# A change to a kernel

A Trainium2 kernel in Tile for eight cores. Each change is traced through the code before it is run; then its result is given, and at the end why.

## The inputs

From the reference program:

~~~python
D_MODEL = 1024
BATCH = 1
SEQ = 256
DEPTH = 2
GRID_W = 64
CTX_LEN = 256
HEAD_DIM = 64
D_MIX = D_MODEL
CONV_CH = D_MIX // 4
NA_HEADS = (3 * D_MIX // 8) // HEAD_DIM
NA_DIM = NA_HEADS * HEAD_DIM
SW_HEADS = (D_MIX - CONV_CH - NA_DIM) // HEAD_DIM
SW_KV_HEADS = 2
SW_DIM = SW_HEADS * HEAD_DIM
SW_KV_DIM = SW_KV_HEADS * HEAD_DIM
CONV_WIDTH = 3
NA_WIN_R = 8
NA_WIN_C = 16
NA_QB = 16
NA_KB = NA_QB + NA_WIN_C
SW_RADIUS = 128
SW_BLOCK = 128
ROPE_THETA = 10000.0
D_FF = 2816
N_EXPERTS = 8
TOP_K = 2
D_FF_EXPERT = 3584
N_DENSE = (DEPTH + 1) // 2
N_MOE = DEPTH // 2
EPS = 1e-6
NEG_INF = -1e30
Q_SPLITS = [CONV_CH, 2 * CONV_CH, 3 * CONV_CH, 3 * CONV_CH + NA_DIM]
KV_OFF = 3 * CONV_CH + NA_DIM + SW_DIM
KV_SPLITS = [NA_DIM, 2 * NA_DIM, 2 * NA_DIM + SW_KV_DIM]
KV_WIDTH = 2 * NA_DIM + 2 * SW_KV_DIM
D_IN = KV_OFF + KV_WIDTH
kernel_name = "hybrid_ctxprefix_conv_natten_swa_moe"
_drawn_inputs = setup_float32
def setup_float32(seed: int = 0) -> dict:
    key = jax.random.key(0)
    ks = iter(jax.random.split(key, 24))
    def nrm(shape, scale):
        return jax.random.normal(next(ks), shape, jnp.float32) * scale
    return {
        'x': nrm((BATCH, SEQ, D_MODEL), 1.0),
        'c': nrm((BATCH, D_MODEL), 1.0),
        'ctx': nrm((BATCH, CTX_LEN, D_MODEL), 1.0),
        'c_ctx': nrm((D_MODEL,), 1.0),
        'w_ada': nrm((DEPTH, D_MODEL, 6 * D_MODEL), 0.5 * D_MODEL ** -0.5),
        'b_ada': nrm((DEPTH, 6 * D_MODEL), 0.02),
        'g_norm1': 1.0 + nrm((DEPTH, D_MODEL), 0.02),
        'g_norm2': 1.0 + nrm((DEPTH, D_MODEL), 0.02),
        'w_in': nrm((DEPTH, D_MODEL, D_IN), D_MODEL ** -0.5),
        'conv_w': nrm((DEPTH, CONV_WIDTH, CONV_CH), CONV_WIDTH ** -0.5),
        'na_rpb': nrm((DEPTH, NA_HEADS, 2 * NA_WIN_R - 1, 2 * NA_WIN_C - 1), 0.1),
        'sw_sink': nrm((DEPTH, SW_HEADS), 0.5),
        'g_mix': 1.0 + nrm((DEPTH, D_MIX), 0.02),
        'w_out': nrm((DEPTH, D_MIX, D_MODEL), D_MIX ** -0.5),
        'ffn_w_gate': nrm((N_DENSE, D_MODEL, D_FF), D_MODEL ** -0.5),
        'ffn_w_up': nrm((N_DENSE, D_MODEL, D_FF), D_MODEL ** -0.5),
        'ffn_w_down': nrm((N_DENSE, D_FF, D_MODEL), D_FF ** -0.5),
        'w_router': nrm((N_MOE, D_MODEL, N_EXPERTS), D_MODEL ** -0.5),
        'moe_w_gate': nrm((N_MOE, N_EXPERTS, D_MODEL, D_FF_EXPERT), D_MODEL ** -0.5),
        'moe_w_up': nrm((N_MOE, N_EXPERTS, D_MODEL, D_FF_EXPERT), D_MODEL ** -0.5),
        'moe_w_down': nrm((N_MOE, N_EXPERTS, D_FF_EXPERT, D_MODEL), D_FF_EXPERT ** -0.5),
        'g_final': 1.0 + nrm((D_MODEL,), 0.02),
    }
def setup_float32(seed=0):
    import zlib
    import numpy as np
    out = dict(_drawn_inputs(seed))
    spreads = {}
    factors = {'g_norm1': 3.727,
     'g_norm2': 3.225,
     'na_rpb': 8.0,
     'sw_sink': 8.0,
     'g_mix': 4.162,
     'g_final': 2.737}
    for name, (base, spread) in spreads.items():
        noise = np.random.default_rng([zlib.crc32(name.encode()), seed]).standard_normal(out[name].shape)
        drawn = base * np.exp(spread * noise) if base else spread * noise
        out[name] = __import__('jax').numpy.asarray(drawn.astype(out[name].dtype))
    for name, factor in factors.items():
        out[name] = (out[name] * factor).astype(out[name].dtype)
    return out
def setup_inputs():
    return {k: jnp.asarray(v).astype(jnp.bfloat16) for k, v in setup_float32(0).items()}
~~~

## The kernel

This version passes the check below. Parts that the changes do not touch are left out, as marked.

~~~python
import numpy as np
import ml_dtypes
import concourse.bass as bass
from concourse import mybir
from contextlib import ExitStack
BF = mybir.dt.bfloat16
F16 = mybir.dt.float16
F32 = mybir.dt.float32
I16 = mybir.dt.int16
I32 = mybir.dt.int32
U32 = mybir.dt.uint32
ALU = mybir.AluOpType
# ... lines 13 to 76 left out
def kernel(tc, ins, outs):
    nc = tc.nc
    V, S, G, T, Q = nc.vector, nc.scalar, nc.gpsimd, nc.tensor, nc.sync
# ... lines 80 to 84 left out
    with ExitStack() as es:
        cp = es.enter_context(tc.sbuf_pool(name="const", bufs=1))
        wk = es.enter_context(tc.sbuf_pool(name="work", bufs=2))
# ... lines 88 to 100 left out
            return wk.tile(shape, dt, name=name, tag="ring", bufs=NW)
        la = wk.tile([128, 10240], I16, name="la", tag="la", bufs=1)
# ... lines 103 to 154 left out
        NT = 3
        wd3 = [cp.tile([128, 1024], BF, name=f"wd3{i}") for i in range(NT)]
        bias_pad = [la_tile(512, BF) for _ in range(3)]
        for t_ in bias_pad:
            V.memset(t_[:, 256:512], 0.0)
        ucv = [cp.tile([32, 258], F16, name=f"ucv{st}") for st in range(2)]
        for st in range(2):
            V.memset(ucv[st][:], 0.0)
        wbank = ps("w", 1)
        def dummy(n):
            for _ in range(n):
                T.matmul(wbank[:], lhsT=zb[:, 0:128], rhs=zb[:], start=True, stop=True)
# ... lines 167 to 177 left out
        V.tensor_tensor(out=cact[:], in0=cex[:], in1=ccb[:], op=ALU.mult)
# ... lines 179 to 181 left out
        def load_rpb(l, eng, after=None):
# ... lines 183 to 196 left out
        def load_win(l):
# ... lines 198 to 207 left out
            yield
            ld(WQ, 64, 768 + p * 192 + s * 128, 1472)
            ld(WQ + 64, 64, 832 + p * 192, 1472)
            yield
# ... lines 212 to 215 left out
            yield
# ... lines 217 to 222 left out
        next(w0)
        Q.dma_start(out=xt[1][:], in_=ins["ctx"][0].rearrange("(t p) f -> p t f", p=128))
        next(w0)
        Q.dma_start(out=tab, in_=d_tab[bass.ds(a, 1)].rearrange("o p c -> p (o c)"))
        Q.dma_start(out=mask2[:], in_=d_mask[bass.ds((a * 2 + s).with_bounds(min_val=0, max_val=3), 1)].rearrange("o p (u t) -> p (o u) t", u=2))
        next(w0)
        n_coll = [0]
        def gather(dst, src, rearrange=False):
            n_coll[0] += 1
            with tc.high_priority(), tc.collective(replica_groups=RG, shared_outs=[dst], sems=1, stream=f"s{n_coll[0]}") as cc:
                (r,) = cc.sems
                if rearrange:
                    inc = cc.remote_dma_broadcast_einops(dst, src, remote_sem=r, rearrange="R p S f -> S p R f")
                else:
                    inc = cc.remote_dma_broadcast_einops(dst, src, remote_sem=r, repeat="R p f -> S p R f")
# ... lines 238 to 245 left out
        def ada_gather(pt, n):
            src = wk.tile([128, 2 * n], F32, name="adasrc", tag="adasrc", bufs=1)
            hold["adasrc"] = V.tensor_copy(src[:], pt[:, 0:2 * n])
# ... lines 249 to 251 left out
        def ada_recv(l, lo, hi, dst):
            n = hi - lo
            red = wk.tile([128, n, 2], F32, name="adared", tag="adared", bufs=1)
            V.tensor_reduce(red[:].rearrange("p n t -> p (n t)"), dst[:].rearrange("p r c -> p c r"), axis=AX.X, op=ALU.add)
            V.tensor_tensor(out=ada[l][:, lo:hi, :], in0=red[:],
                            in1=badaT[:, 48 * l + lo:48 * l + hi].unsqueeze(2).to_broadcast([128, n, 2]), op=ALU.add)
        hold = {}
        dummy(2)
# ... lines 260 to 262 left out
        load_rpb(0, G, hold["adasrc"])
# ... lines 264 to 281 left out
        G.tensor_scalar(nsink[:], in0=sinkb[:], scalar1=fsk, scalar2=osk, op0=ALU.mult, op1=ALU.add)
        G.tensor_scalar_mul(nsink[:], nsink[:], -1.0)
        dcw = cp.tile([32, 2, 3, 32], BF, name="dcw")
        for l in range(2):
            for w in range(3):
                G.tensor_scalar(dcw[:, l, w, :], in0=identb[0:32, 0:32], scalar1=cwf[:, l, w:w + 1], scalar2=None, op0=ALU.mult)
# ... lines 288 to 295 left out
        xres = {st: cp.tile([128, 256], F32, name=f"xres{st}") for st in range(2)}
# ... lines 297 to 304 left out
        def sumsq_v(st):
            V.tensor_tensor_reduce(out=junk2, in0=xt[st][:, 0, :], in1=xt[st][:, 0, :], scale=1.0, scalar=0.0, op0=ALU.mult, op1=ALU.add, accum_out=ssx[:, st, 0:1])
        def sumsq_s(st):
            S.activation(junk, xt[st][:, 1, :], ACT.Square, accum_out=ssx[:, st, 1:2])
        def first_diag(st):
            r, _ = rstd(ssx[:, st, :], 2, 1.0 / 1024, f"f{st}")
# ... lines 311 to 313 left out
            for t in range(2):
                V.scalar_tensor_tensor(d[:, t, 1, :], in0=ident[:], scalar=r[:, t:t + 1], in1=d[:, t, 0, :], op0=ALU.mult, op1=ALU.subtract)
            return d
        def transposes(st, d):
            xTp[st] = [mm() for _ in range(4)]
# ... lines 319 to 322 left out
        def modulate_first(st, on_act=(1, 3, 5, 7)):
            yi = wk.tile([128, 8, 260], I16, name="yfirst", tag=f"yall{st}", bufs=1)
            y = yi[:].bitcast(F16)
            for k in range(8):
# ... lines 327 to 329 left out
                else:
                    V.tensor_scalar(y[:, k, 0:256], in0=src, scalar1=aall[:, k, st:st + 1], scalar2=ada[0][:, k, st:st + 1], op0=ALU.mult, op1=ALU.add)
            yy[st] = y
        def own_residual(st):
# ... lines 334 to 336 left out
            V.tensor_copy(xres[st][:], pt[:, 0:256])
# ... lines 338 to 350 left out
        def norm_cols(st, yai, nm):
            ssum = wk.tile([128, 2], F32, name="ssum", tag="ssum", bufs=2)
            V.tensor_reduce(ssum[:], yai[:, :, 256:260].bitcast(F32).rearrange("p r c -> p c r"), axis=AX.X, op=ALU.add)
            ln = wk.tile([128, 2], F32, name="ln" + nm, tag="rst_l", bufs=3)
            S.activation(ln[:], ssum[:], ACT.Ln, scale=1.0 / 1024, bias=epst[:])
            r = wk.tile([128, 2], F32, name="r" + nm, tag="rst_r2", bufs=4)
            S.activation(r[:], ln[:], ACT.Exp, scale=-0.5)
            rcol[st] = r
            return split(r[:], 2, "n")
# ... lines 360 to 367 left out
        def shift_cols(l, j, parts, name):
# ... lines 369 to 373 left out
            for i0, i1 in ((i, j_) for i, j_ in spans([M for _, _, M in parts])):
# ... lines 375 to 377 left out
        def spans(sizes):
            i = 0
            while i < len(sizes):
# ... lines 381 to 383 left out
                yield i, j
# ... lines 385 to 388 left out
        def make_bias(l):
            for u, half in ((0, 0), (1, 1), (2, 0)):
                pt = pst()
                T.matmul(pt[:, 0:256], lhsT=rev, rhs=rpf[l, u][:].rearrange("p r c -> p (r c)"), start=True, stop=True)
                V.scalar_tensor_tensor(bias[l, u][:, 0:256], in0=pt[:, 0:256], scalar=f8, in1=mask2[:, half, :], op0=ALU.mult, op1=ALU.add)
# ... lines 394 to 409 left out
        def put_v(l, st, pv):
            if l == 0:
                S.copy(vv[l][:, 2 * st:2 * st + 2, :], pv[:, 0:256].rearrange("p (t c) -> p t c", t=2))
            else:
                for t in range(2):
                    V.scalar_tensor_tensor(vv[l][:, 2 * st + t, :], in0=pv[:, t * 128:(t + 1) * 128], scalar=rcol[st][:, t:t + 1], in1=bc["v"][:, st, :], op0=ALU.mult, op1=ALU.add)
        def rope_in(l, pt):
# ... lines 417 to 419 left out
            else:
                V.tensor_tensor(out=q16[:], in0=pt[:, 0:256], in1=Rb[0][:], op=ALU.mult)
# ... lines 422 to 426 left out
        def rope_sum(q16, pr, outs_, cols=None):
            t1 = wk.tile([128, 256], F32, name="rt1", tag="rt1", bufs=1)
            t2 = wk.tile([128, 256], F32, name="rt2", tag="rt2", bufs=1)
            if cols is None:
                V.tensor_tensor(out=t1[:], in0=q16[:], in1=cos, op=ALU.mult)
                V.tensor_tensor(out=t2[:], in0=pr[:, 0:256], in1=sin, op=ALU.mult)
            else:
                V.scalar_tensor_tensor(t1[:], in0=q16[:], scalar=cols[0], in1=cos, op0=ALU.add, op1=ALU.mult)
                V.scalar_tensor_tensor(t2[:], in0=pr[:, 0:256], scalar=cols[1], in1=sin, op0=ALU.add, op1=ALU.mult)
            for dst, sl in outs_:
                V.tensor_tensor(out=dst, in0=t1[:, sl], in1=t2[:, sl], op=ALU.add)
# ... lines 438 to 441 left out
        def conv_in(l, st, pc):
# ... lines 443 to 446 left out
            if l:
                h = wk.tile([32, 256], F32, name="cvh", tag="cvy1", bufs=1)
                S.copy(h[:], pc[0:32, 0:256])
                for t_, i in ((e[:, 0, :], 2), (h[:], 0), (e[:, 1, :], 1)):
                    G.tensor_tensor(out=t_, in0=t_, in1=Rb[st][0:32, :], op=ALU.mult)
                    G.tensor_scalar(t_, in0=t_, scalar1=bc["c"][:, i, st:st + 1], scalar2=None, op0=ALU.add)
                G.tensor_tensor(out=u[:, 1:257], in0=h[:], in1=e[:, 0, :], op=ALU.mult)
            else:
                V.tensor_tensor(out=u[:, 1:257], in0=pc[0:32, 0:256], in1=e[:, 0, :], op=ALU.mult)
            return pc, u, e
        def conv_taps(l, st, pc, u, e):
# ... lines 458 to 460 left out
            V.tensor_tensor(out=y[:], in0=pc[0:32, 256:512], in1=e[:, 1, :], op=ALU.mult)
            return y
        def conv_out(l, y, pay, psm):
            for hh in range(2):
                V.tensor_scalar_mul(pay[64 + 32 * hh:96 + 32 * hh, 128:256], y[:, 128 * hh:128 * hh + 128], gmcf[:, l:l + 1])
            sq = wk.tile([32, 256], BF, name="cvsq", tag="cvsq", bufs=1)
            S.activation(sq[:], y[:], ACT.Square)
            for t in range(2):
                T.matmul(psm[:, 2 + t:3 + t], lhsT=sq[:, t * 128:(t + 1) * 128], rhs=ones15[0:32, :], start=True, stop=True)
        spt = [la_tile(516, F32) for u in range(3)]
        def set_sinks(l):
            for u in range(3):
                V.tensor_copy(spt[u][:, 512:513], nsink[:, u // 2, l:l + 1])
        def mixer(l, st, qo, conv, fill):
            nk = 4 if st == 0 else 2
            W = nk * 128
            k0 = 0 if st == 0 else 256
            c0 = 512 - W
            payi = wk.tile([128, 264], I16, name="pay", tag=f"pay{st}", bufs=1)
            pay = payi[:].bitcast(F16)
            po = pss()
            rows = [slice(64, 128) if u == 2 else slice(0, 64) for u in range(3)]
            qc = [slice(128, 256) if u == 1 else slice(0, 128) for u in range(3)]
            pS, P, rs, PT, d = {}, {}, {}, {}, {}
            def scores(u):
                pS[u] = mm()
                T.matmul(pS[u][:, 0:W], lhsT=qo[rows[u], qc[u]], rhs=kT[l][rows[u], k0:k0 + W], start=True, stop=True)
            def soft(u):
                negm = wk.tile([128, 1], F32, name="negm", tag="negm", bufs=4)
                V.tensor_tensor_reduce(out=spt[u][:, c0:512], in0=pS[u][:, 0:W], in1=bias[l, u] if st == 0 else zb[:, 0:256],
                                       scale=-0.125, scalar=nsink[:, u // 2, l:l + 1], op0=ALU.add, op1=ALU.min, accum_out=negm[:])
                P[u] = wk.tile([128, 516], F16, name="P", tag="P", bufs=2)
                rs[u] = wk.tile([128, 1], F32, name="rs", tag="rs", bufs=4)
                S.activation(P[u][:, 0:W + 1], spt[u][:, c0:513], ACT.Exp, bias=negm[:], scale=-1.0, accum_out=rs[u][:])
            def diag(u):
                ri = wk.tile([128, 1], F32, name="ri", tag="ri", bufs=4)
                V.reciprocal(ri[:], rs[u][:])
                d[u] = wk.tile([128, 128], F16, name="dg", tag="dg", bufs=3)
                V.tensor_scalar_mul(d[u][:], ident[:], ri[:])
            def turn(u):
                pT = pst()
                for kt in range(nk):
                    T.matmul(pT[:, kt * 128:(kt + 1) * 128], lhsT=P[u][:, kt * 128:(kt + 1) * 128], rhs=d[u][:], start=True, stop=True)
                PT[u] = wk.tile([128, 512], F16, name="PT", tag="PT", bufs=2)
                S.copy(PT[u][:, 0:W], pT[:, 0:W])
            def values(u):
                out_ = po2 if u == 2 else po
                for kt in range(nk):
# ... lines 509 to 514 stand in the diff
            diag(0)
            turn(0)
            soft(2)
            diag(1)
            fill()
            turn(1)
            values(0)
            diag(2)
            y = conv_taps(l, st, *conv())
            turn(2)
            values(1)
            g_ = gm[:, l:l + 1]
            sq = wk.tile([128, 256], BF, name="asq", tag="asq", bufs=2)
            S.activation(sq[0:64, :], po[0:64, 0:256], ACT.Square)
            V.tensor_scalar_mul(pay[0:64, 0:256], po[0:64, 0:256], g_[0:64])
            fill()
            po2 = mm()
            values(2)
            psm = pst()
            conv_out(l, y, pay, psm)
            S.activation(sq[64:128, 0:128], po2[64:128, 0:128], ACT.Square)
            V.tensor_scalar_mul(pay[64:128, 0:128], po2[64:128, 0:128], g_[64:128])
            T.matmul(psm[:, 1:2], lhsT=sq[0:64, 128:256], rhs=onesb[0:64, :], start=True, stop=True)
            T.matmul(psm[:, 0:1], lhsT=sq[:, 0:128], rhs=onesb[:], start=True, stop=True)
            p32 = payi[:, 256:264].bitcast(F32)
            V.tensor_copy(p32[:, 2:4], psm[:, 2:4])
            V.tensor_copy(p32[:, bass.ds(s1, 1)], psm[:, 1:2])
            V.tensor_copy(p32[:, bass.ds(s, 1)], psm[:, 0:1])
            mx = wk.tile([128, 8, 264], I16, name="mx", tag=f"mx{st}", bufs=1)
            gather(mx[:], payi[:])
            return mx
        def load_wout(l):
            w = wout[l]
            src = ins["w_out"][l]
            hv = src[256:1024, :].rearrange("(g h c) f -> c g h f", h=3, c=64)
# ... lines 550 to 562 left out
        def a_own(l, j, gi, name):
            t = cp.tile([128, 2], F32, name=name)
            V.tensor_scalar(t[:], in0=adao[l][:, j, :], scalar1=1.0, scalar2=gcol[:, gi:gi + 1], op0=ALU.add, op1=ALU.mult)
            return t
        def outproj(l, st, mx):
            w = wout[l]
            sv = mx[:, :, 256:264].bitcast(F32)
            ms = wk.tile([128, 3, 2], F32, name="ms", tag="ms", bufs=2)
            V.tensor_reduce(ms[:, 0, :], sv[:, :, 2:4].rearrange("p r c -> p c r"), axis=AX.X, op=ALU.add)
            V.tensor_reduce(ms[:, 1:3, :], sv[:, :, 0:2].rearrange("p (g q) c -> p g c q", g=2), axis=AX.X, op=ALU.add)
            r, _ = rstd(ms[:].rearrange("p g c -> p (g c)"), 6, 1.0 / 384, "o")
            hl = split(r[:], 6, "o")
            m16 = mx[:].bitcast(F16)
            yield
            res = []
            pc = mm()
            for half in range(2):
                for rr in range(8):
                    T.matmul(pc[:, half * 128:half * 128 + 128], lhsT=wcv[64:128, rr, half, :], rhs=m16[64:128, rr, 128:256], start=rr == 0, stop=rr == 7)
            res.append(pc[:, 0:256])
            both = mm()
            R = wk.tile([128, 768], F32, name="R", tag="R", bufs=1)
            p1 = pst()
            bcast(hl, range(4), p1)
            S.copy(R[:, 0:512], p1[:])
            for g in range(2):
                po = both[:, 256 * g:256 * g + 256]
                for blk in range(2):
                    for i in range(4):
                        rr = 4 * g + i
                        K = 128 if rr % 2 == blk else 64
                        cs = slice(0, 128) if rr % 2 == blk else slice(128, 256)
                        T.matmul(po[:, blk * 128:blk * 128 + 128], lhsT=w[0:K, rr, :], rhs=m16[0:K, rr, cs], start=i == 0, stop=i == 3)
                res.append(po)
                if g == 0:
                    p2 = pst()
                    bcast(hl, range(4, 6), p2)
                    S.copy(R[:, 512:768], p2[:, 0:256])
            yield
            g1 = adao[l][:, 2, st:st + 1]
            m_ = [wk.tile([128, 256], F32, name=f"om{i}", tag=("fgn", "fgn", "fex")[i], bufs=2) for i in range(3)]
            for i in range(3):
                V.tensor_tensor(out=m_[i][:], in0=res[i], in1=R[:, 256 * i:256 * i + 256], op=ALU.mult)
            V.tensor_tensor(out=m_[0][:], in0=m_[0][:], in1=m_[1][:], op=ALU.add)
            V.scalar_tensor_tensor(xres[st][:], in0=m_[2][:], scalar=g1, in1=xres[st][:], op0=ALU.mult, op1=ALU.add)
            V.scalar_tensor_tensor(xres[st][:], in0=m_[0][:], scalar=g1, in1=xres[st][:], op0=ALU.mult, op1=ALU.add)
            yield
# ... lines 610 to 616 stand in the diff
            for t in range(2):
                T.matmul(pt[:, t:t + 1], lhsT=sq[:, t * 128:(t + 1) * 128], rhs=onesb[:], start=True, stop=True)
            V.tensor_copy(yi[:, 256:260].bitcast(F32), pt[:, 0:2])
            yai = wk.tile([128, 8, 260], I16, name="yall", tag=f"yall{st}", bufs=1)
            gather(yai[:], yi[:])
            yy[st] = yai[:].bitcast(F16)
            return yai
        fw = {}
        def load_ffn():
            fw["g"] = big([128, 8, 352], BF, "fg")
            fw["u"] = big([128, 8, 352], BF, "fu")
            fw["d"] = big([128, 3, 1024], BF, "fd")
            for nm, key in (("g", "ffn_w_gate"), ("u", "ffn_w_up")):
                for h in range(4):
                    bulk(fw[nm][:, 2 * h:2 * h + 2, :], ins[key][0].rearrange("(k p) f -> p k f", p=128)[:, 2 * h:2 * h + 2, :])
            for m in range(2):
                bulk(fw["d"][:, m, :], ins["ffn_w_down"][0, 128 * m:128 * m + 128, :])
            bulk(fw["d"][0:96, 2, :], ins["ffn_w_down"][0, 256:352, :])
        class Ffn:
            def __init__(self, st, hl):
                self.st, self.hl = st, hl
                self.act = wk.tile([128, 3, 256], F16, name="fact", tag=f"fact{st}", bufs=1)
            def gate_up(self, m):
                st = self.st
                M = 128 if m < 2 else 96
                ig, iu = (m, 2 + m) if m < 2 else (4, 5)
                pg, pu = mm(), mm()
                for pt, w in ((pg, fw["g"]), (pu, fw["u"])):
                    for k in range(8):
# ... lines 646 to 651 stand in the diff
                e_ = wk.tile([128, 256], F32, name="fex", tag="fex", bufs=2)
# ... lines 653 to 659 stand in the diff
                V.scalar_tensor_tensor(self.act[0:M, m, :], in0=u_[0:M, :], scalar=bc["f"][0:M, iu, st:st + 1], in1=g_[0:M, :], op0=ALU.add, op1=ALU.mult)
                yield
            def down(self):
                st = self.st
                snd = wk.tile([128, 8, 256], F16, name="snd", tag=f"snd{st}", bufs=1)
                for f2 in range(4):
                    pd = mm()
                    for ff in range(2):
                        f = 2 * f2 + ff
                        for m in range(3):
                            M = 128 if m < 2 else 96
                            T.matmul(pd[:, ff * 256:ff * 256 + 256], lhsT=fw["d"][0:M, m, f * 128:(f + 1) * 128], rhs=self.act[0:M, m, :], start=m == 0, stop=m == 2)
                    dst = snd[:, 2 * f2:2 * f2 + 2, :].rearrange("p k t -> p (k t)")
                    if f2 % 2:
                        V.tensor_copy(dst, pd[:])
                    else:
                        S.copy(dst, pd[:])
                rcv = wk.tile([128, 8, 256], F16, name="rcv", tag=f"rcv{st}", bufs=1)
                gather(rcv[:], snd[:], rearrange=True)
                self.rcv = rcv
            def reduce(self):
                st = self.st
                pa = mm()
                for r in range(8):
                    T.matmul(pa[:, 0:256], lhsT=ident[:], rhs=self.rcv[:, r, :], start=r == 0, stop=r == 7)
                V.scalar_tensor_tensor(xres[st][:], in0=pa[:, 0:256], scalar=adao[0][:, 5, st:st + 1], in1=xres[st][:], op0=ALU.mult, op1=ALU.add)
        moec = cp.tile([128, 928], I16, name="moec")
        iota0 = moec[:, 0:512].bitcast(F16)
        iota1 = moec[:, 512:768].bitcast(BF)
        onesq = moec[:, 768:896].bitcast(BF)
        iota8 = moec[:, 896:928].bitcast(F32).rearrange("p (t e) -> p t e", t=2)
        ew = {}
        def load_w3(e):
            bulk(wd3[e % NT][0:64, :], ins["moe_w_down"][0, e, 0:64, :])
# ... lines 694 to 708 left out
                    bulk(wd[:, m, :], src[64 + 128 * m:192 + 128 * m, :])
                ew[e, 2] = wd
        def load_pieces(q0, q1):
            for q in range(q0, min(q1, 24)):
                load_piece(q)
        def small(shape, nm, dt=F32):
            return wk.tile(shape, dt, name=nm, tag=nm, bufs=1)
        class Route:
            pass
        route = Route()
        def route_consts():
            a21 = a_own(1, 4, 3, "a21")[:, 0:1]
            da = cp.tile([128, 136], F32, name="da")
            V.tensor_scalar_mul(da[:, 0:128], identf[:], a21)
            V.tensor_scalar_mul(da[:, 128:136], wrt[:, bass.ds(pid, 1), :].rearrange("p o e -> p (o e)"), a21)
            route.da = da
            shr = cp.tile([128, 1024], F16, name="shr")
            hl = split(ada[1][:, 24:32, 0], 8, "sh")
            for hf in range(2):
                pt = pst()
                bcast(hl, range(4 * hf, 4 * hf + 4), pt)
                S.copy(shr[:, 512 * hf:512 * hf + 512], pt[:])
            route.shr = shr
            w32 = small([128, 8, 8], "wr32")
            V.tensor_copy(w32[:], wrt[:])
            pt = pst()
            for k in range(8):
                T.matmul(pt[:, 0:8], lhsT=ada[1][:, 24 + k, 0:1].to_broadcast([128, 128]), rhs=w32[:, k, :], start=k == 0, stop=k == 7)
            route.sw = cp.tile([128, 8], F32, name="swr")
            V.tensor_copy(route.sw[:], pt[:, 0:8])
            dgf = cp.tile([128, 128], F32, name="dgf")
            V.tensor_scalar_mul(dgf[:], identf[:], gcol[:, 4:5])
            route.dgf = dgf
        def send_tok(diag, extra, nm):
# ... lines 743 to 749 stand in the diff
                T.matmul(pts[t][:, 0:128 + extra], lhsT=xres[0][:, t * 128:(t + 1) * 128], rhs=diag, start=True, stop=True)
            for t in range(2):
                T.matmul(pts[t][:, 128 + extra:129 + extra], lhsT=sq[:, t * 128:(t + 1) * 128], rhs=onesb[:], start=True, stop=True)
            for t in range(2):
                if t:
                    S.copy(y[:, t * 128:(t + 1) * 128], pts[t][:, 0:128])
                else:
                    V.tensor_copy(y[:, t * 128:(t + 1) * 128], pts[t][:, 0:128])
                V.tensor_copy(pi[:, 256 + 2 * w * t:256 + 2 * w * (t + 1)].bitcast(F32), pts[t][:, 128:128 + w])
            ya = wk.tile([128, 8, 256 + 4 * w], I16, name="tall" + nm, tag="yall0", bufs=1)
            gather(ya[:], pi[:])
            st = small([128, 2, w], "tst" + nm)
            V.tensor_reduce(st[:].rearrange("p t w -> p (t w)"), ya[:, :, 256:256 + 4 * w].bitcast(F32).rearrange("p r c -> p c r"), axis=AX.X, op=ALU.add)
            R, _ = rstd(st[:, :, extra], 2, 1.0 / 1024, nm)
            return ya[:].bitcast(F16), st, R
        def receive_tokens():
            ya, st, R = route.ya, route.st, route.R
            L = small([128, 2, 8], "L")
            v8 = small([128, 2, 8], "v8")
            ix = small([128, 2, 8], "ix", U32)
            V.tensor_tensor(out=L[:], in0=st[:, :, 0:8], in1=R[:].unsqueeze(2).to_broadcast([128, 2, 8]), op=ALU.mult)
            V.tensor_tensor(out=L[:], in0=L[:], in1=route.sw[:].unsqueeze(1).to_broadcast([128, 2, 8]), op=ALU.add)
            for t in range(2):
                V.max(out=v8[:, t, :], in_=L[:, t, :])
                V.max_index(ix[:, t, :], v8[:, t, :], L[:, t, :])
            ixf = small([128, 2, 2], "ixf")
            V.tensor_copy(ixf[:], ix[:, :, 0:2])
            e1, e2 = small([128, 2, 8], "e1"), small([128, 2, 8], "e2")
            l1, l2 = small([128, 2, 8], "l1"), small([128, 2, 8], "l2")
            sl = small([128, 2, 16], "sl", BF)
            ib = [ixf[:, :, j:j + 1].to_broadcast([128, 2, 8]) for j in range(2)]
            V.tensor_tensor(out=e1[:], in0=iota8, in1=ib[0], op=ALU.is_equal)
            V.tensor_tensor(out=e2[:], in0=iota8, in1=ib[1], op=ALU.is_equal)
            V.tensor_tensor(out=sl[:, :, 0:8], in0=e1[:], in1=e2[:], op=ALU.add)
            V.tensor_tensor(out=l1[:], in0=iota8, in1=ib[0], op=ALU.is_gt)
            V.tensor_tensor(out=l2[:], in0=iota8, in1=ib[1], op=ALU.is_gt)
            V.tensor_tensor(out=sl[:, :, 8:16], in0=l1[:], in1=l2[:], op=ALU.add)
# ... lines 787 to 796 left out
            V.scalar_tensor_tensor(lp[:].rearrange("p t e -> p (t e)"), in0=pq[:, 16:32], scalar=1.0,
                                   in1=sl[:, :, 0:8], op0=ALU.add, op1=ALU.mult)
# ... lines 799 to 802 left out
            h2t = wk.tile([128, 2, 8, 128], BF, name="h2t", tag="snd0", bufs=1)
            for t in range(2):
                S.activation(h2f[:, t], ya[:, :, t * 128:(t + 1) * 128], ACT.Copy, scale=R[:, t:t + 1])
                V.tensor_tensor(out=h2t[:, t], in0=h2f[:, t], in1=route.shr[:].rearrange("p (r c) -> p r c", c=128), op=ALU.add)
            route.h2t = h2t
        def gates():
# ... lines 809 to 816 left out
            V.tensor_tensor(out=g[:, 1, :], in0=g[:, 0, :], in1=ex[:], op=ALU.mult)
            route.g = g
        def combine_matrix():
            g = route.g
            ap_ = small([128, 2, 8], "apos")
            V.scalar_tensor_tensor(ap_[:], in0=route.lp[:], scalar=-1.0, in1=route.base[:].unsqueeze(1).to_broadcast([128, 2, 8]), op0=ALU.add, op1=ALU.add)
            sj = small([128, 2, 2], "sj")
            for j, e_ in ((0, route.e1), (1, route.e2)):
                m_ = small([128, 2, 8], f"sjm{j}")
                V.tensor_tensor(out=m_[:], in0=ap_[:], in1=e_[:], op=ALU.mult)
                V.tensor_reduce(sj[:, j, :], m_[:], axis=AX.X, op=ALU.add)
            sg = wk.tile([128, 4, 256], F16, name="sg", tag="mx0", bufs=1)
            gt = wk.tile([128, 2, 512], F16, name="gtm", tag="mx1", bufs=1)
            gu_ = wk.tile([128, 512], F16, name="gtu", tag="R", bufs=1)
            for t in range(2):
                V.tensor_scalar(gt[:, t, :], in0=iota0, scalar1=sj[:, 0, t:t + 1], scalar2=g[:, 0, t:t + 1], op0=ALU.is_equal, op1=ALU.mult)
                V.tensor_scalar(gu_[:], in0=iota0, scalar1=sj[:, 1, t:t + 1], scalar2=g[:, 1, t:t + 1], op0=ALU.is_equal, op1=ALU.mult)
                V.tensor_tensor(out=gt[:, t, :], in0=gt[:, t, :], in1=gu_[:], op=ALU.add)
# ... lines 835 to 846 left out
        def experts():
# ... lines 848 to 855 left out
            hgs = [wk.tile([128, 8, 256], BF, name=f"hg{i}", tag=("yall1", "snd1")[i], bufs=1) for i in range(2)]
# ... lines 857 to 868 left out
            def gather_e(e):
                r1, a1, a2, _ = regs[e]
# ... lines 871 to 881 left out
            def gate_up(e):
                r1, a1, a2, _ = regs[e]
                gu = (ew[e, 0], ew[e, 1])
                hg, act, s_ = hgs[e % 2], act2[e % 2], sact[e % 2]
                Ps = [b_[:].rearrange("p (a c) -> p a c", a=2) for b_ in banks[0:4]]
                where = [(0, 0), (0, 1), (1, 0), (1, 1), (2, 0), (2, 1), (3, 0)]
                for u, (bk, half) in enumerate(where):
                    for k in range(8):
                        T.matmul(Ps[bk][:, half, :].shape_from_register(r1), lhsT=gu[k // 4][:, k % 4, u * 128:u * 128 + 128], rhs=hg[:, k, :].shape_from_register(r1), start=k == 0, stop=k == 7)
                    if u == 1:
                        S.activation(s_[64:128, 0:2, :].shape_from_register(a2), Ps[0][0:64].shape_from_register(a2), ACT.Silu)
                        S.activation(s_[0:64, 1:3, :].shape_from_register(a2), Ps[0][64:128].shape_from_register(a2), ACT.Silu)
                    if u == 3:
                        S.activation(s_[64:128, 2:4, :].shape_from_register(a2), Ps[1][0:64].shape_from_register(a2), ACT.Silu)
                        S.activation(s_[0:64, 3, :].shape_from_register(a1), Ps[1][64:128, 0, :].shape_from_register(a1), ACT.Silu)
                        V.tensor_tensor(out=act[0:64, 3, :], in0=Ps[1][64:128, 1, :], in1=s_[64:128, 0, :], op=ALU.mult)
                    if u == 5:
                        V.tensor_tensor(out=act[:, 0:2, :], in0=Ps[2], in1=s_[:, 1:3, :], op=ALU.mult)
                    if u == 6:
                        V.tensor_tensor(out=act[:, 2, :], in0=Ps[3][:, 0, :], in1=s_[:, 3, :], op=ALU.mult)
            def down(e):
                r1, a1, a2, base = regs[e]
                wd, w3 = ew[e, 2], wd3[e % NT]
# ... lines 905 to 920 left out
            for e in range(8):
                if e < 7:
                    prep(e + 1)
                gate_up(e)
# ... lines 925 to 935 left out
        def finish():
# ... lines 937 to 947 left out
            V.scalar_tensor_tensor(xres[0][:], in0=pa[:, 0:256], scalar=adao[1][:, 5, 0:1], in1=xres[0][:], op0=ALU.mult, op1=ALU.add)
            ya, _, R = send_tok(route.dgf[:], 0, "f")
            ob = wk.tile([128, 2, 8, 128], BF, name="ob", tag="snd1", bufs=1)
            for t in range(2):
                V.tensor_scalar_mul(ob[:, t], ya[:, :, t * 128:(t + 1) * 128], R[:, t:t + 1])
                Q.dma_start(out=out[0, t * 128:(t + 1) * 128, :], in_=ob[:, t].rearrange("p r c -> p (r c)"))
        def filler(*work):
            todo = list(work)
            def fill(n=1):
                for _ in range(n):
                    if todo:
                        todo.pop(0)()
            fill.rest = lambda: fill(len(todo))
            return fill
        def nothing(n=1):
            pass
        kv_tiles(0)
        dummy(4)
# ... lines 966 to 975 left out
        dummy(3)
        transposes(0, d)
        ada_recv(0, 0, 16, d00)
        V.scalar_tensor_tensor(aall[:], in0=ada[0][:, 8:16, :], scalar=1.0, in1=colsT[:, 0:8].unsqueeze(2).to_broadcast([128, 8, 2]), op0=ALU.add, op1=ALU.mult)
# ... lines 980 to 988 left out
        rope_sum(qk, prk, [(kT[0][:, 0:256], slice(0, 256))])
        prq = rope_rot(qq_)
        transposes(1, d)
        modulate_first(1, (0, 1, 3, 5, 7))
        qx = q_tile(0)
        rope_sum(qq_, prq, q_outs(qx))
        pcx = proj(0, 0, WC, 96)
        cvx = conv_in(0, 0, pcx)
        pkc = proj(0, 1, WK, 128)
        S.copy(kT[0][:, 256:512], pkc[:, 0:256])
        make_bias(0)
        set_sinks(0)
        load_wout(0)
        load_wcv(0)
        for i in range(2):
            wada[0, 1 + i] = big([128, 2048], BF, f"wada0{1 + i}")
            for h in range(2):
                bulk(wada[0, 1 + i][:, 1024 * h:1024 * h + 1024], ins["w_ada"][0, :, 2048 * (1 + i) + 1024 * h:2048 * (1 + i) + 1024 * h + 1024])
        load_ffn()
        bulk(moec[:], d_moe[:, :])
        def v_x():
            pv = proj_v(0, 0)
            V.tensor_copy(vv[0][:, 0:2, :], pv[:, 0:256].rearrange("p (t c) -> p t c", t=2))
        def v_ctx():
            pv = proj_v(0, 1)
            V.tensor_copy(vv[0][:, 2:4, :], pv[:, 0:256].rearrange("p (t c) -> p t c", t=2))
        def ctx_q():
            pq = proj(0, 1, WQ, 128)
            hold["q"] = q_tile(1)
            for dst, sl in q_outs(hold["q"]):
                V.tensor_copy(dst, pq[:, sl])
        def ctx_c():
            hold["c"] = conv_in(0, 1, proj(0, 1, WC, 96))
        def ada01():
# ... lines 1023 to 1033 stand in the diff
        for i in range(2):
            wada[1, i] = big([128, 3072], BF, f"wada1{i}")
            for h in range(4):
                bulk(wada[1, i][:, 768 * h:768 * h + 768], ins["w_ada"][1, :, 3072 * i + 768 * h:3072 * i + 768 * h + 768])
        w1 = load_win(1)
        next(w1)
        next(w1)
        next(w1)
        load_rpb(1, Q)
        load_wout(1)
        load_pieces(0, 3)
        def after_ada01():
            ada_recv(0, 16, 48, hold["d01"])
            set_shift(0, 3)
            own_cols()
            own_ada(0, 2, 6)
            hold["a20"] = a_own(0, 4, 2, "a20")
        def ffn_cols():
            parts = [(fw["g"], 0, 128), (fw["g"], 128, 128), (fw["u"], 0, 128), (fw["u"], 128, 128), (fw["g"], 256, 96), (fw["u"], 256, 96)]
            bc["f"] = shift_cols(0, 3, parts, "bcf")
            bc["nf"] = cp.tile([128, 6, 2], F32, name="bcnf")
            for i0, i1, M in ((0, 4, 128), (4, 6, 96)):
                V.tensor_scalar_mul(bc["nf"][0:M, i0:i1, :], bc["f"][0:M, i0:i1, :], -1.0)
        def mix_cols():
            w = win[1]
            t = shift_cols(1, 0, [(w, WK, 128), (w, WQ, 128), (w, WV, 128), (w, WC, 32), (w, WC + 32, 32), (w, WC + 64, 32)], "bcm")
            bc["c"] = t[0:32, 3:6, :]
            hl = split(t[:, 0:3, :].rearrange("p i t -> p (i t)"), 6, "bm")
            pt = pst()
            bcast(hl, (4, 5), pt)
            for i in range(2):
                for h in range(2):
                    T.matmul(pt[:, 256 + 2 * i:258 + 2 * i], lhsT=rot, rhs=hl[:, h, 2 * i:2 * i + 2], start=h == 0, stop=h == 1)
            bc["v"] = cp.tile([128, 2, 128], F32, name="bcv")
            V.tensor_copy(bc["v"][:], pt[:, 0:256].rearrange("p (t c) -> p t c", t=2))
            rb = cp.tile([128, 4], F32, name="bcr")
            V.tensor_copy(rb[:], pt[:, 256:260])
            bc["k"] = (t[:, 0, 0:1], rb[:, 0:1])
            bc["q"] = (t[:, 1, 0:1], rb[:, 2:3])
            bc["kc"] = t[:, 0, 1:2]
        def ada1():
            pt = mm()
# ... lines 1076 to 1112 stand in the diff
        set_shift(1, 0)
        own_ada(1, 0, 6)
        a11 = a_own(1, 1, 1, "a11")
        yx = send_norm(0, a11[:, 0:1])
        fc.down()
        load_pieces(7, 10)
        mix_cols()
        kv_tiles(1)
        hlx = norm_cols(0, yx, "x1")
        pk_ = proj(1, 0, WK, 128)
        norm_rows(0, hlx)
        qk = rope_in(1, pk_)
        pq_ = proj(1, 0, WQ, 128)
        qq_ = rope_in(1, pq_)
        pv = proj_v(1, 0)
        prk = rope_rot(qk)
        put_v(1, 0, pv)
        rope_sum(qk, prk, [(kT[1][:, 0:256], slice(0, 256))], bc["k"])
        fc.reduce()
        yc = send_norm(1, a11[:, 1:2])
        prq = rope_rot(qq_)
        qx = q_tile(0)
        rope_sum(qq_, prq, q_outs(qx), bc["q"])
        pcx = proj(1, 0, WC, 96)
        cvx = conv_in(1, 0, pcx)
        make_bias(1)
        route_consts()
        dummy(6)
        hlc = norm_cols(1, yc, "c1")
        pkc = proj(1, 1, WK, 128)
        norm_rows(1, hlc)
        kc32 = wk.tile([128, 256], F32, name="kc32", tag="rt1", bufs=1)
        V.tensor_tensor(out=kc32[:], in0=pkc[:, 0:256], in1=Rb[1][:], op=ALU.mult)
        V.tensor_scalar(kT[1][:, 256:512], in0=kc32[:], scalar1=bc["kc"], scalar2=None, op0=ALU.add)
# ... lines 1147 to 1153 stand in the diff
            pass
        dummy(6)
        route.ya, route.st, route.R = send_tok(route.da[:], 8, "m")
        expert_banks()
        dummy(6)
        receive_tokens()
        gates()
        experts()
        finish()
~~~

## The check

Each version is built for the chip and then run in the instruction-level simulator with its race detector on. The run must end, and the outputs must be finite and agree with the reference within bounds. A version can fail by a data race, a semaphore race, a deadlock, NaN or inf, wrong values, a read of memory that it has not written, or a refusal by the build. The simulator fills memory that was never written with NaN and refuses most reads of bytes that still belong to an earlier tile. Tile gives a tile its slot at its first write; tiles of one tag take their slots in the order in which the code first writes them, while other ready work may be reordered; a deadlock over slots is found when the kernel is built.

## Change 1, to the kernel above

~~~diff
--- before.py
+++ after.py
@@ -509,6 +509,7 @@
                     T.matmul(out_[rows[u], qc[u]], lhsT=vv[l][:, (kt if st == 0 else 2 + kt), rows[u]], rhs=PT[u][:, kt * 128:(kt + 1) * 128], start=kt == 0, stop=kt == nk - 1)
             for u in range(3):
                 scores(u)
+            fill()
             soft(0)
             soft(1)
             fill()
@@ -610,7 +611,7 @@
         def send_norm(st, acol):
             yi = wk.tile([128, 260], I16, name="ysrc", tag=f"ysrc{st}", bufs=1)
             y = yi[:].bitcast(F16)
-            sq = wk.tile([128, 256], BF, name="xsq", tag="xsq", bufs=2)
+            sq = wk.tile([128, 256], BF, name="xsq", tag="xsq", bufs=1)
             S.activation(sq[:], xres[st][:], ACT.Square)
             V.tensor_scalar_mul(y[:, 0:256], xres[st][:], acol)
             pt = pst()
@@ -646,6 +647,7 @@
                         T.matmul(pt[0:M, 0:256], lhsT=w[:, k, m * 128:m * 128 + M], rhs=yy[st][:, k, 0:256], start=k == 0, stop=k == 7)
                 if m == 0:
                     norm_rows(st, self.hl)
+                yield
                 R = Rb[st]
                 g_ = wk.tile([128, 256], F32, name="fgn", tag="fgn", bufs=2)
                 V.tensor_tensor(out=g_[0:M, :], in0=pg[0:M, 0:256], in1=R[0:M, :], op=ALU.mult)
@@ -653,7 +655,7 @@
                 S.activation(e_[0:M, :], g_[0:M, :], ACT.Exp, scale=-1.0, bias=bc["nf"][0:M, ig, st:st + 1])
                 S.activation(e_[0:M, :], e_[0:M, :], ACT.Ln, bias=onef[0:M])
                 S.activation(e_[0:M, :], e_[0:M, :], ACT.Exp, scale=-1.0)
-                u_ = wk.tile([128, 256], F32, name="fup", tag="fup", bufs=1)
+                u_ = wk.tile([128, 256], F32, name="fup", tag="fup", bufs=2)
                 V.tensor_tensor(out=u_[0:M, :], in0=pu[0:M, 0:256], in1=R[0:M, :], op=ALU.mult)
                 yield
                 V.scalar_tensor_tensor(g_[0:M, :], in0=g_[0:M, :], scalar=bc["f"][0:M, ig, st:st + 1], in1=e_[0:M, :], op0=ALU.add, op1=ALU.mult)
@@ -743,7 +745,7 @@
             w = 1 + extra
             pi = wk.tile([128, 256 + 4 * w], I16, name="tsrc" + nm, tag="ysrc0", bufs=1)
             y = pi[:].bitcast(F16)
-            sq = wk.tile([128, 256], BF, name="xsq", tag="xsq", bufs=2)
+            sq = wk.tile([128, 256], BF, name="xsq", tag="xsq", bufs=1)
             S.activation(sq[:], xres[0][:], ACT.Square)
             pts = [mm(), mm()]
             for t in range(2):
@@ -1023,11 +1025,11 @@
             pt = mm()
             ada_mm(pt, 16, 0, 32, lambda i: (wada[0, i // 16], (i % 16) * 128))
             hold["d01"] = ada_gather(pt, 32)
-        fill = filler(v_x, v_ctx, lambda: dummy(1))
+        fill = filler(nothing, v_x, v_ctx, lambda: dummy(1))
         mxx = mixer(0, 0, qx, lambda: cvx, fill)
+        ada01()
         ctx_q()
         ctx_c()
-        ada01()
         own_residual(0)
         own_residual(1)
         V.tensor_copy(identf[:], identb)
@@ -1076,37 +1078,50 @@
             ada_mm(pt, 0, 0, 48, lambda i: (wada[1, i // 24], (i % 24) * 128))
             hold["d1"] = ada_gather(pt, 48)
         ox = outproj(0, 0, mxx)
-        fill = filler(lambda: dummy(6), lambda: (dummy(2), next(ox)), lambda: (dummy(1), next(ox), after_ada01()))
+        def send_x2():
+            next(ox)
+            hold["yx"] = send_norm(0, hold["a20"][:, 0:1])
+        fill = filler(lambda: (dummy(3), next(ox)), lambda: (next(ox), after_ada01()), send_x2, lambda: dummy(1))
         mxc = mixer(0, 1, hold["q"], lambda: hold["c"], fill)
         load_pieces(3, 5)
-        next(ox)
-        yx = send_norm(0, hold["a20"][:, 0:1])
-        for _ in outproj(0, 1, mxc):
-            pass
+        yx = hold["yx"]
+        set_sinks(1)
+        ffn_cols()
+        ada1()
+        for t_ in wd3:
+            V.memset(t_[64:128, :], 0.0)
+        dummy(4)
+        hlx = norm_cols(0, yx, "x2")
+        fx = Ffn(0, hlx)
+        oc = outproj(0, 1, mxc)
+        gx = [fx.gate_up(i) for i in range(3)]
+        next(gx[0])
+        next(oc)
+        next(gx[0])
+        next(oc)
+        next(gx[1])
+        next(oc)
         yc = send_norm(1, hold["a20"][:, 1:2])
         load_wcv(1)
-        ffn_cols()
-        ada1()
-        set_sinks(1)
-        for t_ in wd3:
-            V.memset(t_[64:128, :], 0.0)
-        dummy(6)
-        hlx = norm_cols(0, yx, "x2")
-        fx = Ffn(0, hlx)
-        for m_ in range(2):
-            for _ in fx.gate_up(m_):
-                pass
-        for _ in fx.gate_up(2):
-            pass
+        next(gx[0])
+        next(gx[1])
+        next(gx[2])
+        next(gx[1])
         hlc = norm_cols(1, yc, "c2")
         fc = Ffn(1, hlc)
-        for _ in fc.gate_up(0):
-            pass
+        gc = [fc.gate_up(i) for i in range(3)]
+        next(gx[2])
+        next(gc[0])
+        next(gx[2])
+        next(gc[0])
         fx.down()
-        for _ in fc.gate_up(1):
-            pass
-        for _ in fc.gate_up(2):
-            pass
+        next(gc[1])
+        next(gc[0])
+        next(gc[1])
+        next(gc[2])
+        next(gc[1])
+        next(gc[2])
+        next(gc[2])
         load_pieces(5, 7)
         fx.reduce()
         ada_recv(1, 0, 48, hold["d1"])
@@ -1147,7 +1162,7 @@
         pvc = proj_v(1, 1)
         put_v(1, 1, pvc)
         load_pieces(10, 11)
-        fill = filler(lambda: dummy(3), lambda: dummy(2), lambda: dummy(2), lambda: dummy(2))
+        fill = filler(nothing, lambda: dummy(3), lambda: dummy(2), lambda: dummy(2), lambda: dummy(2))
         mxx = mixer(1, 0, qx, lambda: cvx, fill)
         dummy(14)
         for _ in outproj(1, 0, mxx):
~~~

### Trace

1. The diff in order:
   - `mixer`: one more `fill()` after the three `scores`.
   - `send_norm` and `send_tok`: tag `xsq` goes from 2 to 1 buffers.
   - `gate_up`: a new `yield` between the matmuls and the evacuation; tag `fup` goes from 1 to 2 buffers.
   - Layer 0 filler gains a leading `nothing`, and `ada01()` moves before `ctx_q()`.
   - The second mixer's filler is redistributed, with `send_x2` inside it.
   - `outproj(0, 1)`, `Ffn(0)` and `Ffn(1)` are interleaved by explicit `next` calls.
   - Layer 1 filler gains a leading `nothing`.

2. Fill counts. `mixer` now calls `fill()` four times: after scores, after `soft(1)`, after `diag(1)`, and before `po2 = mm()`. The layer 0 list is nothing, `v_x`, `v_ctx`, dummy, so both `vv` writes are still traced before `values(0)`. The second list has four entries, all run. The layer 1 list has five, so its last dummy is dropped; it writes only `wbank`.

3. Is `hold["yx"]` set before use, and are its inputs ready? `outproj` has three yields. Fill 1 runs stage 1 (`ms`, `rstd`, `hl`). Fill 2 runs stage 2 (`pc`, `both`, `R`), then `after_ada01()`, which makes `adao[0]` and `a20`. Fill 3 runs stage 3, which reads `adao[l][:, 2, st:st + 1]`, and then `send_norm(0, a20)`. `ada01()`, which sets `hold["d01"]`, precedes all of it. `hold["yx"]` is set in fill 3 and read after the mixer.

4. Does the early gather into tag `yall0` overwrite a live tile? The older holder is `yfirst`, whose x readers are the projections ending with `v_x` in the first mixer. The second mixer takes `hold["q"]` and `hold["c"]`, built from st 1. The remote write goes through `shared_outs=[dst]`, as in every gather here. The early rebinding of `yy[0]` meets no reader until `gx[0]`.

5. PSUM `mm` slots in the second mixer. The bank count is on a left-out line, but `xTp[st] = [mm() for _ in range(4)]` keeps four together. At fill 2, after soft(0) and soft(1), a high count is `pS[2]`, outproj `pc`, `both`, and perhaps the conv `pc` held by `hold["c"]`: four. If a left-out helper in `after_ada01` takes another, `pS[2]` is freed by the reduce of `soft(2)`, which needs no `mm` slot. Its `P[2]` needs `turn(0)`, which uses a `pst` tile. Stage 3 frees `pc` and `both` before `po2`. No cycle shows.

6. Stage counts of `gate_up`: matmuls (s1), evacuation and exponentials (s2), the two final vector operations (s3).
   - `gx[0]`: first call, after first `next(oc)`, after `send_norm`: 3.
   - `gx[1]`: before third `next(oc)`, then twice: 3.
   - `gx[2]`: once in the block after `load_wcv(1)`, then twice around `gc[0]`: 3.
   - `gc[0]`: two before `fx.down()`, one after: 3. `gc[1]` and `gc[2]`: 3 each.
   
   All three slices of `fx.act` are traced before `fx.down()`. The later `fc.down()` follows all of `gc`. `oc` gets 3, so `xres[1]` is updated before `send_norm(1, ...)`.

7. `norm_rows(0)` runs in s1 of `gx[0]`, before any s2 reads `Rb[0]`. `hlc` exists before `gc[0]` s1, which fills `Rb[1]` before the other s2 stages of `gc`. Each generator reads its own `st`.

8. Slots of tag `fgn`, 2 buffers.
   - `gx[0]` s2 writes A (`g_`), kept until s3.
   - `oc` stage 3 writes B (`m_[0]`) and then C (`m_[1]`).
   - `gx[0]` s3 is traced after `oc` stage 3 and `send_norm`.
   
   So A, B and C are wanted with two slots. Is this a deadlock? B cannot be released before C is written, since `m_[0] += m_[1]` reads C. C therefore needs A released. The last accessors of A are the two `scalar_tensor_tensor` of `gx[0]` s3. They read A, `e_` A, `u_` A and `bc["f"]`, and write A in place and `act`, tag `fact0`, its only holder. None reads `xres[1]`, B or C, and none needs an `fgn` slot. First-write order binds only A before B before C, so s3 is ready work that can be placed ahead of C. A then frees and C proceeds: delay, not a cycle.

9. The other tags there. `fex` holds A (`e_`) and `m_[2]`: two in two slots; `gx[1]`'s `e_` comes after s3 of `gx[0]`. `fup` holds at most A and the next in two slots. `R` has one writer at a time: `ox` finished in fill 3 before `oc` stage 2.

10. `mm` in the interleaving: `pg0`, `pu0` free at `gx[0]` s2. Then `pc`, `both`, `pg1`, `pu1` make four. `pc` and `both` wait on C, which waits only on `gx[0]` s3, and that needs no PSUM slot. `gx[2]` s1 asks for more only afterwards, by when those are free. In the second part, `gx[2]` plus `gc[0]` s1 hold four at most; `gx[2]` s2 precedes `gc[0]` s1, so really two.

11. `xsq` with one buffer: the Square writes it, two small matmuls read it, and no later step of the same call needs a second one. The next call waits for those matmuls. In `send_tok` the readers are also the two `onesb` matmuls.

12. Space: `xsq` gives back 256 × 2 = 512 bytes per partition and `fup` adds 1024, a net 512 bytes. The total cannot be formed from the printed lines.

13. Moved writes. `set_sinks(1)` now follows the layer 0 mixers, whose reads of `spt` column 512 precede it. `load_wcv(1)` follows the third `next(oc)`, so the wcv reads of layer 0 in stage 2 precede the refill. The memsets of `wd3[64:128]` touch other rows than `load_w3`'s `[0:64]`. `ffn_cols()` follows `set_shift(0, 3)` and runs before `gx[0]` s2, which uses `bc["nf"]`.

14. Engines: no new operand form appears. Everything moved is an existing instruction. The Trainium skill's PSUM page wants two engines kept apart per bank and quadrant; each PSUM tile has its own bank and the generators only carry tiles across code.

15. Collectives: every core traces the same new order, and each gather has its own `stream=f"s{n_coll[0]}"`, so the early send of `yx` shares no stream with the mixer's gather. `adasrc`, one buffer, is reused by `ada1` after the `ada01` send; the order between those two is unchanged.

16. Weighing: no certain fault is found. The riskiest new access is the third `fgn` tile, `m_[1]` in `oc` stage 3, while `g_` of `gx[0]` is live; it closes because `V.scalar_tensor_tensor(self.act[0:M, m, :] ...)` depends on nothing in `oc`. A small remainder lies in the unformed space total and left-out helpers. The forecast is a pass.

Verdict before the run: it passes the check (chance of passing: 79 in 100).

### Result

The version deadlocked.

~~~text
concourse.bass_interp.DeadlockException: Deadlock detected!
Tile lb_2065 (needed by I-2066, InstMemset from kernel.py::854) is waiting for a slot of tag 'la' of pool 'work' (bufs=1); all of that tag's slots are held by la_105.
Tile yall_1420 (needed by I-1422, InstRemoteDMABroadcastHostgenTriggerAnt from kernel.py::232) is waiting for a slot of tag 'yall0' of pool 'work' (bufs=1); all of that tag's slots are held by yall_869.
Tile yall_1632 (needed by I-1634, InstRemoteDMABroadcastHostgenTriggerAnt from kernel.py::232) is waiting for a slot of tag 'yall1' of pool 'work' (bufs=1); all of that tag's slots are held by yall_1196.
Tile mrcv0_2069 (needed by I-3249, InstRemoteDMABroadcastHostgenTriggerAnt from kernel.py::232) is waiting for a slot of tag 'rcv0' of pool 'work' (bufs=1); all of that tag's slots are held by rcv_1320.
Tile om1_1180 (needed by I-1183, InstTensorTensor from kernel.py::606) is waiting for a slot of tag 'fgn' of pool 'work' (bufs=2); all of that tag's slots are held by fgn_1102, om0_1179.
Tile gu1_1465 (needed by I-1466, InstDMACopy from kernel.py::113) is waiting for a slot of tag 'ring' of pool 'work' (bufs=11); all of that tag's slots are held by fd_473, fg_471, fu_472, gu0_1389, gu0_728, gu0_925, gu1_733, gu1_930, wd_1384, wd_738, win1_705.
If the tiles on a line above must be live at the same time, raise bufs= for their tag or give some of them another tag.
Core 0, ins I-1184, InstTensorTensor from kernel.py::606 deadlocked waiting for instruction I-1183, InstTensorTensor from kernel.py::606 to start in instruction I-1184
Core 0, ins I-1185, InstTensorTensor from kernel.py::607 deadlocked waiting for instruction I-1183, InstTensorTensor from kernel.py::606 to complete in instruction I-1185
Core 0, ins I-1185, InstTensorTensor from kernel.py::607 deadlocked waiting for instruction I-1184, InstTensorTensor from kernel.py::606 to start in instruction I-1185
[cut]
~~~

## Trying a fix

The `fgn` line is the root: `om1_1180` (I-1183, line 606) finds both slots held by `fgn_1102` and `om0_1179`. `fgn_1102` is `g_` of `gx[0]`, whose last readers come only in the call after `load_wcv(1)`; `om0_1179` is read by I-1185 at line 607, which waits for `om1`. I-1184 and I-1185 wait for their predecessors to start, so these Vector instructions keep traced order, and the releasing pair stands behind I-1183. Step 8 counted three tiles but let that pair pass. The other tile lines likely follow; the rest is cut. The change set this off by tracing the third `next(oc)` between the second and third calls of `gx[0]`. Moving that third call has the release traced first, without memory. No other printed interleaving exceeds its tag's slots.

~~~diff
--- before.py
+++ after.py
@@ -1101,8 +1101,8 @@
         next(oc)
         next(gx[1])
+        next(gx[0])
         next(oc)
         yc = send_norm(1, hold["a20"][:, 1:2])
         load_wcv(1)
-        next(gx[0])
         next(gx[1])
         next(gx[2])
~~~

The third call of `gx[0]` now ends `g_`, `e_` and `u_` before `m_[0]` and `m_[1]` are written, so `fgn` holds two tiles at most. Every generator still gets three calls, and the four `mm` tiles live there do not change. No memory is added. What remains is a fault after this point that the deadlock hid, in a left-out helper's tag or in the order of the collectives; a pass is likely. Chance of passing: 86 in 100.

The patched version passed the check.

The pass confirms that tracing the third call of `gx[0]` ahead of the third `next(oc)` clears the slot wait; the patched version was not run on a chip. It removes the slot wait itself and keeps the rest of the interleaving; that gate stage now stands ahead of the send of `yc`. Three `fgn` buffers should also clear this wait, for 1024 more bytes per partition, but that was not run and the space total is not printed. That no other interleaving exceeds its slots rests partly on left-out `mm` counts.

## Why change 1 failed

The rule that decides the case is that, on an engine that keeps traced order as Vector does here, tiles live together need that many slots in traced order, because a release traced behind a blocked first write on that engine is not placed ahead of it. The message supports this: the `m_[2]` product writes another tag's tile and still waits for its predecessor to start.

In the kernel before the change, each `outproj` and each `gate_up` was drained before the other kind began, so no `g_` was live beside `m_[0]` and `m_[1]`.

On a chip. The build stops while the instructions are being ordered, so no program exists and nothing reaches a chip.

The trace in hindsight. Step 8 went wrong. It counted the three tiles correctly, then closed with "s3 is ready work that can be placed ahead of C. A then frees and C proceeds". That assumed that Tile would place the later stage first, though these Vector instructions keep traced order.

Step 10 reused the assumption for PSUM: "`pc` and `both` wait on C, which waits only on `gx[0]` s3". Step 16 named the right access as riskiest but closed it by data independence alone, which does not show that the releasing instruction is issued before the blocked one. The stage counts of step 6 and the byte sums of step 12 stand: the patched version keeps three calls for each generator and adds no memory.

To carry over. When generators sharing a tag are interleaved, count the tag's live tiles in traced order at each first write. If that count exceeds `bufs` and the engine keeps traced order, do not rely on a release traced later on that engine being moved ahead, even when it has no data dependence on the waiting tile.
